# A change to a kernel

A Trainium2 kernel in Tile. Each change is traced through the code before it is run; then its result is given, and at the end why.

## The inputs

From the reference program:

~~~python
D_MODEL = 1024
BATCH = 1
SEQ = 256
DEPTH = 2
GRID_W = 64
CTX_LEN = 256
N_EVEN = (DEPTH + 1) // 2
N_ODD = DEPTH // 2
N_MOD = 9
D_FF = 2816
NORM_EPS = 1e-6
MIX_WIDTH = D_MODEL
A_WIDTH = MIX_WIDTH // 2
A_HEADS = 4
A_QK_DIM = A_WIDTH // (2 * A_HEADS)
A_V_DIM = 2 * A_QK_DIM
B_WIDTH = MIX_WIDTH - A_WIDTH
AB_IN = 3 * A_WIDTH + 3 * B_WIDTH
HY_IN = 3 * B_WIDTH
HY_ORDER = 2
HY_SHORT = 3
HY_EMB = 33
HY_BANDS = (HY_EMB - 1) // 2
HY_FILTER_HID = 64
HY_INNER = 2
HY_FILTER_STD = 0.03
HY_TARGET = 1e-2
HY_MAX_DECAY = math.log(HY_TARGET) / 0.3
HY_MIN_DECAY = math.log(HY_TARGET) / 1.5
C_WIDTH = MIX_WIDTH
C_HEADS = 16
C_HEAD_DIM = C_WIDTH // C_HEADS
NA_ROWS_MAX = 8
NA_COLS = 16
ROPE_BASE = 10000.0
QBLOCK = 128
kernel_name = 'hybrid_diffattn_hyena_natten_macaron_dit'
~~~

The reference program's inputs, by name, type and shape:

~~~text
x: float32 [1, 256, 1024]
c: float32 [1, 1024]
ctx: float32 [1, 256, 1024]
c_ctx: float32 [1024]
mod_w: float32 [2, 1024, 9216]
mod_b: float32 [2, 9216]
norm_w: float32 [2, 3, 1024]
ffn_w1: float32 [2, 2, 1024, 2816]
ffn_w3: float32 [2, 2, 1024, 2816]
ffn_w2: float32 [2, 2, 2816, 1024]
ab_w_in: float32 [1, 1024, 3072]
ab_w_out: float32 [1, 1024, 1024]
diff_lambda: float32 [1, 4, 64]
diff_subln_w: float32 [1, 128]
hy_conv_w: float32 [1, 3, 1536]
hy_conv_b: float32 [1, 1536]
hy_f_w0: float32 [1, 33, 64]
hy_f_b0: float32 [1, 64]
hy_f_w1: float32 [1, 2, 64, 64]
hy_f_b1: float32 [1, 2, 64]
hy_f_freq: float32 [1, 64]
hy_f_wout: float32 [1, 64, 2048]
hy_bias: float32 [1, 2, 512]
na_w_in: float32 [1, 1024, 3072]
na_w_out: float32 [1, 1024, 1024]
na_rpb: float32 [1, 16, 15, 31]
final_norm_w: float32 [1024]
~~~

## The kernel

This version passes the check below. Parts that the changes do not touch are left out, as marked.

~~~python
import math
from contextlib import ExitStack
import numpy as np
import concourse.bass as bass
import concourse.tile as tile
from concourse import mybir
from concourse._compat import with_exitstack
F32 = mybir.dt.float32
F32R = mybir.dt.float32r
AF = mybir.ActivationFunctionType
ALU = mybir.AluOpType
AX = mybir.AxisListType
PSUM = bass.MemoryType.PSUM
DRAM = bass.MemoryType.DRAM
P = 128
D = 1024
NDC = D // P
LAT = 256
TOK = 512
DFF = 2816
FB = 256
NFB = DFF // FB
EPS = 1e-6
LAM_INIT = 0.8 - 0.6 * math.exp(-0.3 * 0)
MAGIC = 1.5 * 2.0**23
TWO_PI = 2.0 * math.pi
PI_LO = 3.1415925
C1 = 6.28125
C2 = float(np.float32(math.floor((TWO_PI - C1) * 2.0**20) / 2.0**20))
C3 = TWO_PI - C1 - C2
NEG = -1.0e30
# ... lines 32 to 38 stand in the diff
KEPT_W = CST_W + NDC * TOK + 920
def constants():
    f32 = np.float32
    cst = np.zeros((P, CST_W), f32)
    cst[:, _CO["ident"]] = np.eye(P)
# ... lines 44 to 52 stand in the diff
    ok = (k[None] >= start[:, None]) & (k[None] < start[:, None] + 16)
    cst[:, _CO["mask"]] = np.tile(np.where(ok, 0.0, NEG), (2, 1))
    n = LAT
    t = np.linspace(0.0, 1.0, n, dtype=f32)
    w = f32(2.0 * math.pi / n) * np.arange(n, dtype=f32)
    bands = np.linspace(1e-4, 15, 16, dtype=f32)
    ang = (bands[:, None] * w[None]).astype(f32).astype(np.float64)
    tmp[:33] = np.concatenate([t[None].astype(np.float64), np.cos(ang), -np.sin(ang)])
    inv = (f32(10000.0) ** (-np.arange(16, dtype=f32) / f32(16))).astype(f32)
    tt = np.arange(n)
    pos = np.stack([tt // 64, tt % 64]).astype(f32)
    d = np.arange(P) % 64
    a = (pos[d // 32] * inv[d % 16][:, None]).astype(f32).astype(np.float64)
# ... lines 66 to 83 stand in the diff
    def tile(self, shape, dt, **kw):
        size = 4 * math.prod(shape[1:])
        if size >= 1024:
            kw["align_bytes"] = min(size & -size, 2048)
        return self.pool.tile(shape, dt, **kw)
@with_exitstack
def tile_dit(ctx: ExitStack, tc: tile.TileContext, a: dict, out: bass.AP, dbg=None):
# ... lines 91 to 103 stand in the diff
    pd = ctx.enter_context(tc.tile_pool(name="pd", bufs=2, space=PSUM))
    ps_ = ctx.enter_context(tc.tile_pool(name="ps", bufs=2, space=PSUM))
    dr = ctx.enter_context(tc.tile_pool(name="dr", bufs=1, space=DRAM))
    def pair(pool, tag, dt, name):
        t = pool.tile([P, 2, TOK], dt, tag=tag, name=name)
        return t[:, 0], t[:, 1]
    def H(dt=F32R, name="h"):
        return pair(hp, "h", dt, name)
    def G(dt=F32R, name="g"):
        return pair(gp, "g", dt, name)
    def M(dt=F32R, name="m"):
        return pair(mp, "m", dt, name)
    def T(dt=F32, w=TOK, name="t"):
        return tp.tile([P, w], dt, tag="t", name=name)
    def X(name="x"):
        return xp.tile([P, LAT], F32, tag="x", name=name)
    def PU():
        return pu.tile([P, TOK], F32, tag="u", name="pu")
    def PD():
        return pd.tile([P, TOK], F32, tag="d", name="pd")
    def PS():
        return ps_.tile([P, TOK], F32, tag="s", name="ps")
    V = nc.vector
    S = nc.scalar
    def split(hi, lo, src, eng=V):
        S.activation(hi, src, AF.Copy)
        eng.tensor_tensor(lo, src, hi.bitcast(F32), op=ALU.subtract)
    def mm3(ps, wh, wl, xh, xl, start, stop):
        nc.tensor.matmul(ps, wh, xh, start=start, stop=False)
        nc.tensor.matmul(ps, wh, xl, start=False, stop=False)
        nc.tensor.matmul(ps, wl, xh, start=False, stop=stop)
    kept = const.tile([P, KEPT_W], F32, name="kept")
    used = [0]
    def keep(w):
        used[0] += w
        return kept[:, used[0] - w : used[0]]
    cst = keep(CST_W)
    nc.sync.dma_start(cst, a["cst"])
# ... lines 142 to 148 stand in the diff
    V.memset(nhalf, -0.5)
    w0 = T(name="w0")
    nc.sync.dma_start(w0[:33, :64], a["hy_f_w0"][0])
    nc.sync.dma_start(w0[:33, 192:448], a["tmp"][:33])
    nc.sync.dma_start(w0[:64, 64:192].rearrange("p (i f) -> p i f", i=2), a["hy_f_w1"][0].rearrange("i p f -> p i f"))
# ... lines 154 to 162 stand in the diff
    V.tensor_copy(fcol, pst[:, 16:20])
    sF = keep(NDC * 38).rearrange("p (k f) -> p k f", k=NDC)
    V.memset(sF, 0.0)
    S.activation(sF[:, :, 6:8], pst[:, :16].rearrange("p (s k) -> p k s", s=2), AF.Silu)
    prow = T(name="prow")
    V.memset(prow[:, :128], 0.0)
    ROWS = {}
    r = 0
    for nm, src, n in (
        ("nw", a["norm_w"].rearrange("l i (k p) -> (l i k) p", p=P), 48),
        ("fw", a["final_norm_w"].rearrange("(k p) -> k p", p=P), 8),
        ("cw", a["hy_conv_w"].rearrange("o j (k p) -> (o j k) p", p=P), 36),
# ... lines 175 to 181 stand in the diff
    pst = PS()
    nc.tensor.transpose(pst[:, :P], prow[:, :P], ident)
    V.tensor_copy(pcol, pst[:, :P])
    def col(nm, i=0, n=1):
        return pcol[:, ROWS[nm] + i : ROWS[nm] + i + n]
    modb = keep(144).rearrange("p (l f) -> p l f", l=2)
    for l in range(2):
        mrow = T(name="mrow")
        nc.gpsimd.dma_start(mrow[:72, :P], a["mod_b"][l].rearrange("(k p) -> k p", p=P))
        pst = PS()
        nc.tensor.transpose(pst[:, :72], mrow[:72, :P], ident[:72, :72])
        V.tensor_copy(modb[:, l], pst[:, :72])
    res = [keep(TOK) for d in range(NDC)]
    modT = [keep(144).rearrange("p (k s) -> p k s", s=2) for l in range(2)]
    def raw():
        return wp.tile([P, 8, 256], F32, tag="raw", bufs=3, name="raw")
    def mod_rows(l, i, k, n, f):
        return a["mod_w"][l][P * k : P * k + P * n, D * i + f[0] : D * i + f[1]]
    def mod_finish(l, batch, sums):
        for b, i in enumerate(batch):
            V.tensor_tensor(
                modT[l][:, 8 * i : 8 * i + 8].rearrange("p (h q) s -> p h q s", h=2),
                sums(b),
                modb[:, l, 8 * i : 8 * i + 8].rearrange("p (h q) -> p h q", h=2).unsqueeze(3).to_broadcast([P, 2, 4, 2]),
# ... lines 206 to 231 stand in the diff
                                 tile_position=(0, 32 * j))
        if not last:
            return
        part = sp.tile([P, 512], F32, tag="part", bufs=1, name="part")
        S.activation(part, ps, AF.Copy)
        ps2 = PS()
        n = 4 * len(batch)
        for q in range(4):
            nc.tensor.matmul(ps2[:, n * q : n * q + n], part[:, P * q : P * q + P], sel[:, :n], start=True, stop=True)
        mod_finish(l, batch, lambda b: ps2[:, : 4 * n].rearrange("p (q b h s) -> p b h q s", q=4, h=2, s=2)[:, b])
    def mod_row(l, batch, i, k):
        mw = gp.tile([P, 2, 512], F32, tag="g", name="mw")
        nc.sync.dma_start(mw, mod_rows(l, i, k, 1, (0, D)).rearrange("p (h f) -> p h f", h=2))
# ... lines 245 to 256 left out
        ps = mod_acc["ps"]
# ... lines 258 to 269 left out
    for l, bs in ((0, ((4, 3, 5), (7, 6, 8))), (1, ((1, 0, 2), (4, 3, 5), (7, 6, 8)))):
        mod_queue += [x for b in bs for i in b for x in [(mod_row, l, b, i, k) for k in range(NDC)] + [(mod_sum, l, b, i)]]
    for x in range(len(mod_queue) - 3, -1, -1):
        if mod_queue[x][0] == mod_sum:
            mod_queue.insert(x + 2, mod_queue.pop(x))
    def mod_some(n):
        for _ in range(n):
            if mod_queue:
                f, *x = mod_queue.pop(0)
                f(*x)
    def mod_until(l, i):
        n = [x for x, m in enumerate(mod_queue) if m[1] == l and m[3] == i]
        if n:
# ... lines 283 to 317 stand in the diff
        for i in range(3):
            ps = PD()
            if i == 0:
                nc.tensor.matmul(ps[:64, :256], w0[:33, :64], w0[:33, 192:448], start=True, stop=True)
            else:
                nc.tensor.matmul(ps[:64, :256], w0[:64, 64 * i : 64 * i + 64], hid, start=True, stop=True)
            x = T(name="fx")[:64, :LAT]
            V.tensor_scalar(x, ps[:64, :256], fcol[:64, i : i + 1], freq, op0=ALU.add, op1=ALU.mult)
            n = T(name="fn")[:64, :LAT]
            V.tensor_scalar(n, x, 1.0 / TWO_PI, MAGIC, op0=ALU.mult, op1=ALU.add)
            V.tensor_scalar(n, n, MAGIC, None, op0=ALU.subtract)
            for cc in (C1, C2, C3):
                V.scalar_tensor_tensor(x, n, -cc, x, op0=ALU.mult, op1=ALU.add)
            V.tensor_scalar(x, x, PI_LO, -PI_LO, op0=ALU.min, op1=ALU.max)
            if i < 2:
                hid = T(name="hid")[:64, :LAT]
                S.activation(hid, x, AF.Sin)
        hid = T(name="hid")
        for q in range(2):
            S.activation(hid[:64, LAT * q : LAT * q + LAT], x, AF.Sin)
            S.activation(hid[64:, LAT * q : LAT * q + LAT], x, AF.Sin, scale=1.0 - 2 * q)
            V.memset(hid[64:, LAT * q : LAT * q + 1], 0.0)
        return hid
    taps = {}
    def filter_taps(o, psum, hid, wo, win, skip, tab):
        aa, bb = taps[o] = [], []
# ... lines 344 to 381 stand in the diff
        for d in range(NDC):
            q = acc if d == 0 else X("sq")
            S.activation(q, res[d][:, sl], AF.Square)
            if 0 < d < NDC - 1:
                V.tensor_tensor(acc, acc, q, op=ALU.add)
        st = PS()
        for t in range(2):
            ts_ = slice(P * t, P * t + P)
            nc.tensor.matmul(st[:, t : t + 1], acc[:, ts_], ones, start=True, stop=False)
            nc.tensor.matmul(st[:, t : t + 1], q[:, ts_], ones, start=False, stop=True)
        rs = sp.tile([P, 2], F32, tag="rs", name="rs")
        V.tensor_scalar(rs, st[:, :2], 1.0 / D, EPS, op0=ALU.mult, op1=ALU.add)
        nc.gpsimd.tensor_tensor(rs, rs, nhalf[:, :2], op=ALU.pow)
        return rs
    def token_rstd(s):
        rs = token_rs(s)
# ... lines 398 to 400 left out
        bs = sp.tile([P, LAT], F32, tag="bs", name="bs")
        S.activation(bs, bc[:, :LAT], AF.Copy)
        return bs
    class Adaln:
        def __init__(self, l, k):
            self.l, self.k, self.h, self.bs = l, k, [], {}
        def stats(self, s):
            self.bs[s] = token_rstd(s)
        def stream(self, s):
            l, k = self.l, self.k
            if s not in self.bs:
                self.stats(s)
            bs = self.bs[s]
            sl = slice(LAT * s, LAT * s + LAT)
            A = sp.tile([P, 8], F32, tag="A", name="A")
            V.scalar_tensor_tensor(A, modT[l][:, (3 * k + 1) * 8 : (3 * k + 2) * 8, s], 1.0,
                                   col("nw", (3 * l + k) * 8, 8), op0=ALU.add, op1=ALU.mult)
            for d in range(NDC):
                if len(self.h) == d:
                    self.h.append(H(name="h"))
                hi, lo = self.h[d]
                B = modT[l][:, 3 * k * 8 + d, s : s + 1]
                x = X("xr")
                V.scalar_tensor_tensor(x, res[d][:, sl], A[:, d : d + 1], bs, op0=ALU.mult, op1=ALU.mult)
                S.activation(hi[:, sl], x, AF.Identity, bias=B)
                V.scalar_tensor_tensor(lo[:, sl], x, B, hi[:, sl].bitcast(F32), op0=ALU.add, op1=ALU.subtract)
    def whalf(src, name, shape=(8, P), eng=V):
        hi = wp.tile([P, *shape], F32R, tag="whi", name=name + "h")
        lo = wp.tile([P, *shape], F32R, tag="wlo", name=name + "l")
        split(hi, lo, src, eng)
        return hi, lo
    def wload(src):
        w = raw()
        nc.sync.dma_start(w, src.rearrange("(k p) f -> p k f", p=P))
        return w
    def pieces(r):
        return [whalf(r[:, :, P * c : P * c + P], "w") for c in range(2)]
    def gates(l, i, half):
        g = sp.tile([P, 8, 2], F32, tag="gate", name="gate")
        V.tensor_scalar(g, modT[l][:, 8 * i : 8 * i + 8, :], 0.5 if half else 1.0, None, op0=ALU.mult)
        return g
    def add_gated(d, ps, g, s, o=None):
        sl = slice(LAT * s, LAT * s + LAT)
        po = sl if o is None else slice(o, o + LAT)
        V.scalar_tensor_tensor(res[d][:, sl], ps[:, po], g[:, d, s : s + 1], res[d][:, sl], op0=ALU.mult, op1=ALU.add)
    def products(outs, ws, h, sl):
        for k in range(NDC):
            for ps, (wh, wl) in zip(outs, ws):
# ... lines 449 to 456 stand in the diff
        all_ = span(streams)
        w1, w3, w2 = a["ffn_w1"][l, j], a["ffn_w3"][l, j], a["ffn_w2"][l, j]
        def up(b, c):
            parts = [span([s]) for s in streams] if b == NFB - 1 and c == 1 else [all_]
            if b == 0:
                p1, p3 = first[2 * c : 2 * c + 2]
            else:
                p1, p3 = [PD() if (b, c) == (1, 0) else PU() for _ in range(2)]
                w = [whalf(r[:, :, P * c : P * c + P], "w") for r in raws[b]]
            sg = T(name="sg")
            g = G(name="g")
            for sl in parts:
# ... lines 469 to 501 left out
        n = len(streams)
        ws = ws or ffn_first(l, j, nc.gpsimd)
        first = [PU() for _ in range(4)]
        for s in streams:
            products(first, ws, h, span([s]))
        for b in range(NFB):
            if b > 0:
                raws[b] = [wload(w[:, FB * b : FB * b + FB]) for w in (w1, w3)]
            up(b, 0)
            if b == 1:
                mods(-1)
                gate = gates(l, 6 * j + 2, True)
            if b > 0 and b % n == 0:
# ... lines 515 to 527 stand in the diff
        for s in streams:
            products(outs, ws, h, span([s]))
        for i, ps in enumerate(outs):
            emits[i // 2](i % 2, ps)
    def project_v(src, n0, h, emit, psum):
        r = wload(src[:, n0 : n0 + FB])
        ws = [whalf(r[:, 4 * kk : 4 * kk + 4], "v", (4, FB)) for kk in range(2)]
        for t in range(4):
            ps = psum()
            sl = slice(P * t, P * t + P)
            for k in range(NDC):
                wh, wl = ws[k // 4]
                mm3(ps[:, :FB], h[k][0][:, sl], h[k][1][:, sl], wh[:, k % 4], wl[:, k % 4], k == 0, k == 7)
            emit(t, ps)
    def out_project(src, ks, z, gate, streams, mods=None, after=None):
        n = len(ks)
        m = 8 // n
        for b in range(n // 2):
            w = raw().rearrange("p a b -> p (a b)").rearrange("p (k f) -> p k f", k=n)
            nc.sync.dma_start(w, src[P * ks[0] : P * ks[0] + P * n, FB * m * b : FB * m * b + FB * m].rearrange("(k p) f -> p k f", p=P))
            ws = [whalf(w[:, :, P * m * c : P * m * c + P * m], "w", (n, P * m)) for c in range(2)]
            last = after and b == n // 2 - 1
            outs = [(ws[c], i) for c in range(2) for i in range(m)]
            for ss in ([[s] for s in streams] if last else [streams]):
                sl = span(ss)
                wd = sl.stop - sl.start
                for q, ((wh, wl), i) in enumerate(outs):
                    if q % 2 == 0 or wd == TOK:
                        ps = PD()
                    o = q % 2 * LAT if wd == LAT else 0
                    cs = slice(P * i, P * i + P)
                    for k in range(n):
                        mm3(ps[:, o : o + wd], wh[:, k, cs], wl[:, k, cs], *[x[:, sl] for x in z[k]], k == 0, k == n - 1)
                    for s in ss:
                        add_gated(2 * m * b + q, ps[:, o : o + wd], gate, s, LAT * s - sl.start)
                if last:
                    after(ss[0])
            if mods:
                mods(b)
# ... lines 567 to 584 left out
    def mixer_ab(ad, mods, after):
# ... lines 586 to 591 left out
        V.tensor_reduce(lsum, lpr, axis=AX.X, op=ALU.add)
# ... lines 593 to 595 left out
        V.tensor_scalar(nlam, nlam, LAM_INIT, None, op0=ALU.subtract)
        sub8 = keep(1)
        V.tensor_scalar(sub8, col("sw"), 1.0 - LAM_INIT, None, op0=ALU.mult)
        win, wout = a["ab_w_in"][0], a["ab_w_out"][0]
        rope = T(name="rope")
# ... lines 601 to 604 left out
        def emit_qk(o):
            def emit(i, ps):
                i += o
                scale = 0.125 if i < 4 else 1.0
                hi, lo = qk[i] = G(name="qk")
                u, sw = X("u"), X("sw")
                S.activation(u, ps[:, :LAT], AF.Copy, scale=scale)
                S.activation(hi[:, LAT:], ps[:, LAT:], AF.Copy, scale=scale)
                V.scalar_tensor_tensor(lo[:, LAT:], ps[:, LAT:], scale, hi[:, LAT:].bitcast(F32), op0=ALU.mult, op1=ALU.subtract)
                V.stream_shuffle(sw, u, list(range(16, 32)) + list(range(16)))
                nc.gpsimd.tensor_tensor(u, u, cosT, op=ALU.mult)
                V.tensor_tensor(sw, sw, sinT, op=ALU.mult)
                V.tensor_tensor(u, u, sw, op=ALU.add)
                split(hi[:, :LAT], lo[:, :LAT], u)
            return emit
        vs = {}
        def emit_v(b):
            def emit(t, ps):
                if b == 0:
                    vs[t] = M(name="v")
                sl = slice(FB * b, FB * b + FB)
                split(vs[t][0][:, sl], vs[t][1][:, sl], ps[:, :FB])
            return emit
        oT = {}
        def head(hd):
# ... lines 630 to 632 left out
            for s in range(2):
                nk = 4 if s == 0 else 2
                n = P * nk
                at = [PS() for _ in range(nk // 2)]
                for qt in range(2):
                    qs = slice(LAT * s + P * qt, LAT * s + P * qt + P)
                    pss = [PU(), PU()]
                    for i in range(3):
                        for m in range(2):
                            pr = slice(64 * m, 64 * m + 64)
                            nc.tensor.matmul(pss[m][:, :n], (qh, qh, ql)[i][pr, qs], (kh, kl, kh)[i][pr, TOK - n :],
# ... lines 644 to 646 left out
                    V.tensor_tensor(s1[:, 3:4], s1[:, 2:3], nlam, op=ALU.mult)
                    S.activation(e1[:, :n], e1[:, :n], AF.Copy, scale=s1[:, 3:4])
                    V.scalar_tensor_tensor(e0[:, :n], e0[:, :n], s0[:, 2:3], e1[:, :n], op0=ALU.mult, op1=ALU.add)
                    transposed(at, e0, nk, qt)
                po = PU()
# ... lines 652 to 658 stand in the diff
                ch = o + i
                w0, w1, w2 = (col("cw", 12 * j + ch) for j in range(3))
                y = T(name="cv")
                S.activation(y, ps, AF.Identity, scale=w1, bias=col("cb", ch))
                y3 = y.rearrange("p (s t) -> p s t", s=2)
                p3 = ps.rearrange("p (s t) -> p s t", s=2)
# ... lines 665 to 747 stand in the diff
            for i, hd in enumerate(hds):
                q = T(name="sq")
                S.activation(q, oT[hd], AF.Square)
                for t in range(4):
                    nc.tensor.matmul(st[:, 4 * i + t : 4 * i + t + 1], q[:, P * t : P * t + P], ones, start=True, stop=True)
            n = 4 * len(hds)
            rs = sp.tile([P, 16], F32, tag="rs16", name="rs16")
            V.tensor_scalar(rs[:, :n], st[:, :n], 1.0 / P, EPS, op0=ALU.mult, op1=ALU.add)
            nc.gpsimd.tensor_tensor(rs[:, :n], rs[:, :n], nhalf[:, :n], op=ALU.pow)
            for i, hd in enumerate(hds):
                bc = PS()
                for t in range(4):
                    k = 4 * i + t
                    nc.tensor.matmul(bc[:, P * t : P * t + P], rs[:, k : k + 1].to_broadcast([P, P]), ident, start=True, stop=True)
                x = T(name="on")
# ... lines 763 to 808 stand in the diff
        rpb = a["na_rpb"]
        mask = cst[:, _CO["mask"]].unsqueeze(1).to_broadcast([P, 6, 64])
        z, qs, ks, vs = [], {}, {}, {}
        def turned(x):
            return x.rearrange("p (r c) -> p r c", r=4)[:, :, ::-1]
        def project_q(half):
            qt_ = gp.tile([P, 2, 2, LAT], F32R, tag="g", name="q")
            qs[half] = [(qt_[:, i, 0], qt_[:, i, 1]) for i in range(2)]
            def emit(i, ps):
                u = X("u")
                S.activation(turned(u), ps[:, :LAT].rearrange("p (r c) -> p r c", r=4), AF.Copy, scale=0.125)
                split(*qs[half][i], u)
# ... lines 821 to 824 left out
        def project_vs(half):
            vt = vs[half] = [(mp, fp)[half % 2].tile([P, 2, 4, 2, 64], F32R, tag="mf"[half % 2], name="v") for _ in range(2)]
            def emit(t, ps):
# ... lines 828 to 830 left out
        def position(hd):
            b = T(name="bias")[:, :384]
            b3 = b.rearrange("p (e c) -> p e c", e=6)
            for r2 in range(2):
                src = bass.AP(tensor=rpb.tensor, offset=hd * 465 + (5 - r2) * 31 - 48, ap=[[1, 64], [31, 6], [1, 64]])
# ... lines 836 to 838 left out
        def scores(half, i):
# ... lines 840 to 842 left out
            for qt in range(2):
# ... lines 844 to 846 left out
                for x, y, n in ((qh, kh, 0), (qh, kl, 1), (ql, kh, 2)):
                    for m in range(2):
                        pr = slice(64 * m, 64 * m + 64)
# ... lines 850 to 861 left out
        def values(half, i, es):
            vt = vs[half]
            po = PU()
            for m in range(2):
                at = [PS() for _ in range(2)]
# ... lines 867 to 887 left out
        gate = gates(1, 5, False)
# ... lines 889 to 905 left out
    def final():
        rs = token_rs(0)
        ob = [G(F32, name="ob") for _ in range(2)]
        ps = [[PU() for _ in range(2)] for _ in range(2)]
        for d in range(NDC):
            x = X("fin")
            S.activation(x, res[d][:, :LAT], AF.Copy, scale=col("fw", d))
            for t in range(2):
                nc.tensor.transpose(ps[t][d // 4][:, P * (d % 4) : P * (d % 4) + P], x[:, P * t : P * t + P], ident)
        for hf in range(2):
            for t in range(2):
                if t:
                    V.tensor_scalar(ob[t][hf], ps[t][hf], rs[:, t : t + 1], None, op0=ALU.mult)
                else:
                    S.activation(ob[t][hf], ps[t][hf], AF.Copy, scale=rs[:, t : t + 1])
                nc.sync.dma_start(out[0, P * t : P * t + P, 512 * hf : 512 * hf + 512], ob[t][hf])
    def tap(nm):
        if dbg and nm in dbg["taps"]:
            for d in range(NDC):
                nc.sync.dma_start(dbg["taps"][nm][d], res[d])
# ... lines 926 to 953 stand in the diff
        def f(s):
            if s == 0:
                mod_until(l, 3 * k)
            ads[l, k].stream(s)
        return f
    def mods(ns, first=None, until=None):
        def f(b, part=0):
            if b < 0:
                if first:
                    mod_until(*first)
            elif b < NFB - 2:
                mod_some(ns[part])
# ... lines 966 to 985 left out
def kernel(**inputs):
# ... lines 987 to 1000 left out
    for i, (shape, dtype) in enumerate(_OUTS):
        dt = _mybir.dt.from_np(_np.dtype(dtype))
        outs.append(nc.dram_tensor(f"out_{i}_dram", shape, dt, kind="ExternalOutput").ap())
# ... lines 1004 to 1008 left out
~~~

## The check

Each version is built for the chip and then run in the instruction-level simulator with its race detector on. The run must end, and the outputs must be finite and agree with the reference within bounds. A version can fail by a data race, a semaphore race, a deadlock, NaN or inf, wrong values, a read of memory that it has not written, or a refusal by the build. The simulator fills memory that was never written with NaN and refuses most reads of bytes that still belong to an earlier tile. Tile gives a tile its slot at its first write; tiles of one tag take their slots in the order in which the code first writes them, while other ready work may be reordered; a deadlock over slots is found when the kernel is built.

## Change 1, to the kernel above

~~~diff
--- before.py
+++ after.py
@@ -32,7 +32,7 @@
 NT = 10
 _CO = {}
 _n = 0
-for _name, _w in (("ident", 128), ("sel", 8), ("row", 63), ("wf", 3), ("mask", 64)):
+for _name, _w in (("ident", 128), ("sel", 8), ("row", 63), ("mask", 64)):
     _CO[_name] = slice(_n, _n + _w)
     _n += _w
 CST_W = _n
@@ -44,9 +44,6 @@
     tmp = np.zeros((P, 256), f32)
     cst[:, _CO["sel"]] = np.tile(np.eye(32)[:, :8], (4, 1))
     cst[:, _CO["row"]] = np.arange(63) == 31
-    wf = np.full((P, 3), 2.0 / 512)
-    wf[0] = 1.0 / 512, 2.0 / 512, 0.0
-    cst[:, _CO["wf"]] = wf
     c = 63 - np.arange(64)
     start = np.clip(c - 8, 0, 48)
     k = np.arange(64)
@@ -66,18 +63,17 @@
     rope = np.zeros((P, 2 * n), f32)
     rope[:, :n] = np.cos(a)
     rope[:, n:] = np.sin(a) * np.where((d % 32) < 16, -1.0, 1.0)[:, None]
-    tf = np.outer(np.arange(n), np.arange(n)) % 512
-    th = tf * (2.0 * math.pi / 512)
-    fc = np.cos(th)
-    fs = -np.sin(th)
-    fs[:, 0] = (-1.0) ** np.arange(n)
+    at = np.concatenate([np.arange(0, n, 2), np.arange(1, n, 2)])
+    th = np.outer(at, 2 * np.arange(P) + 1) % 1024 * (2.0 * math.pi / 1024)
+    fc, fs = np.cos(th), -np.sin(th)
+    sg = np.repeat([1.0, -1.0], P)[:, None]
+    halves = lambda m: m.reshape(2, P, -1).transpose(1, 0, 2).reshape(P, -1)
+    dft = np.concatenate([halves(fc), halves(fs), fc.T, fs.T, (sg * fc).T, (-sg * fs).T], 1).astype(f32)
     lo = math.log(1e-2) / 1.5
     hi = math.log(1e-2) / 0.3
     deltas = np.abs(np.linspace(lo, hi, 512, dtype=f32))
     win = np.exp((-t[:, None] * deltas[None]).astype(f32).astype(np.float64))
-    rows = lambda m: m.reshape(2, P, -1).transpose(1, 0, 2).reshape(P, -1)
-    dft = np.concatenate([rows(fc), rows(fs), rows(fs.T)], 1).astype(f32)
-    return {"cst": cst, "rope": rope, "tmp": tmp, "dft": dft, "win": rows(win).astype(f32)}
+    return {"cst": cst, "rope": rope, "tmp": tmp, "dft": dft, "win": halves(win[at] / 256).astype(f32)}
 class _Pool:
     def __init__(self, pool):
         self.pool = pool
@@ -91,13 +87,13 @@
     nc = tc.nc
     dbg = dbg or {}
     const = ctx.enter_context(tc.tile_pool(name="const", bufs=1))
-    wp = _Pool(ctx.enter_context(tc.tile_pool(name="wp", bufs=4)))
+    wp = _Pool(ctx.enter_context(tc.tile_pool(name="wp", bufs=3)))
     hp = _Pool(ctx.enter_context(tc.tile_pool(name="hp", bufs=8)))
     gp = _Pool(ctx.enter_context(tc.tile_pool(name="gp", bufs=10)))
     mp = _Pool(ctx.enter_context(tc.tile_pool(name="mp", bufs=6)))
     fp = _Pool(ctx.enter_context(tc.tile_pool(name="fp", bufs=3)))
+    tb = _Pool(ctx.enter_context(tc.tile_pool(name="tb", bufs=3)))
     tp = _Pool(ctx.enter_context(tc.tile_pool(name="tp", bufs=NT)))
-    mwp = _Pool(ctx.enter_context(tc.tile_pool(name="mwp", bufs=2)))
     xp = _Pool(ctx.enter_context(tc.tile_pool(name="xp", bufs=6)))
     sp = _Pool(ctx.enter_context(tc.tile_pool(name="sp", bufs=2)))
     pu = ctx.enter_context(tc.tile_pool(name="pu", bufs=4, space=PSUM))
@@ -142,7 +138,6 @@
     ident = cst[:, _CO["ident"]]
     sel = cst[:, _CO["sel"]]
     row = cst[:, _CO["row"]]
-    wf = cst[:, _CO["wf"]]
     ones = keep(1)
     V.memset(ones, 1.0)
     nhalf = keep(32)
@@ -154,9 +149,9 @@
     crow = T(name="crow")
     V.memset(crow[:20, :P], 0.0)
     for s, src in enumerate((a["c"].rearrange("o (k p) -> (o k) p", p=P), a["c_ctx"].rearrange("(k p) -> k p", p=P))):
-        nc.gpsimd.dma_start(crow[8 * s : 8 * s + 8, :P], src)
-    for r, src in ((16, a["hy_f_b0"]), (17, a["hy_f_b1"][0]), (19, a["hy_f_freq"])):
-        nc.gpsimd.dma_start(crow[r : r + src.shape[0], :64], src)
+        nc.scalar.dma_start(crow[8 * s : 8 * s + 8, :P], src)
+    for r, src in ((16, a["hy_f_b0"]), (17, a["hy_f_b1"][0, 0:1]), (18, a["hy_f_b1"][0, 1:2]), (19, a["hy_f_freq"])):
+        nc.scalar.dma_start(crow[r : r + 1, :64], src)
     pst = PS()
     nc.tensor.transpose(pst[:, :20], crow[:20, :P], ident[:20, :20])
     fcol = keep(4)
@@ -175,7 +170,7 @@
         ("cb", a["hy_conv_b"].rearrange("o (k p) -> (o k) p", p=P), 12),
         ("sw", a["diff_subln_w"], 1),
     ):
-        nc.gpsimd.dma_start(prow[r : r + n, : src.shape[1]], src)
+        (nc.scalar if nm == "nw" else nc.gpsimd).dma_start(prow[r : r + n, : src.shape[1]], src)
         ROWS[nm] = r
         r += n
     pcol = keep(P)
@@ -206,26 +201,16 @@
                 op=ALU.add,
             )
     mod_acc = {}
-    mod_rest = {}
-    def mod_load(l, i, g, mws=None):
-        mws = mws or [gp.tile([P, 2, 512], F32, tag="g", name="mw") for _ in range(2)]
-        for c in range(2):
-            k0 = 4 * (g % 2) + 2 * c
-            nc.sync.dma_start(mws[c], mod_rows(l, i, k0, 2, (512 * (g // 2), 512 * (g // 2) + 512)).rearrange("(k p) f -> p k f", p=P))
-        return mws
-    mwa = [mwp.tile([P, 8, 2, 512], F32, tag="mw", name="mw") for _ in range(2)]
-    def mod_ahead(n, l, i):
-        for g in range(4):
-            mod_rest[i, g] = mod_load(l, i, g, [mwa[g // 2][:, 4 * n + 2 * (g % 2) + c] for c in range(2)])
     def mod_group(l, batch, i, g):
         u = 2 * batch.index(i) + g // 2
         first, last = u == 0 and g % 2 == 0, u == 2 * len(batch) - 1 and g % 2 == 1
         if first:
             mod_acc["ps"] = PS()
         ps = mod_acc["ps"]
-        mws = mod_rest.pop((i, g), None) or mod_load(l, i, g)
-        for c, mw in enumerate(mws):
+        for c in range(2):
             k0 = 4 * (g % 2) + 2 * c
+            mw = gp.tile([P, 2, 512], F32, tag="g", name="mw")
+            nc.sync.dma_start(mw, mod_rows(l, i, k0, 2, (512 * (g // 2), 512 * (g // 2) + 512)).rearrange("(k p) f -> p k f", p=P))
             for k in range(2):
                 j = 2 * c + k
                 nc.tensor.matmul(ps[32 * j : 32 * j + 32], sF[:, k0 + k, 6 - 2 * u : 38 - 2 * u], mw[:, k], start=first, stop=last,
@@ -283,35 +268,32 @@
             mod_some(n[-1] + 1)
     TR = [[dr.tile([P, 512], F32, name=f"TR{o}{f}") for f in range(2)] for o in range(2)]
     TI = [[dr.tile([P, 512], F32, name=f"TI{o}{f}") for f in range(2)] for o in range(2)]
-    TN = [dr.tile([1, 512], F32, name=f"TN{o}") for o in range(2)]
     def load_x(s):
         xin = raw().rearrange("p a b -> p (a b)").rearrange("p (t c) -> p t c", t=2)
         nc.sync.dma_start(xin, a[("x", "ctx")[s]][0].rearrange("(t p) c -> p t c", p=P))
-        return xin
-    def take_x(s, xin):
         for d in range(NDC):
             pst = PU()
             for t in range(2):
                 nc.tensor.transpose(pst[:, P * t : P * t + P], xin[:, t, P * d : P * d + P], ident)
             S.activation(res[d][:, LAT * s : LAT * s + LAT], pst[:, :LAT], AF.Copy)
-    def tables(n, hi, lo):
-        for i in range(n):
+    def tables(first, n, hi, lo):
+        for i in range(first, first + n):
             r = T(name="dftr")
             nc.sync.dma_start(r, a["dft"][:, 512 * i : 512 * i + 512])
             split(hi(i), lo(i), r)
     def filter_tables():
-        wo = mp.tile([P, 2, TOK], F32, tag="m", name="wo")
-        src = a["hy_f_wout"][0].rearrange("j (o i c) -> j o i c", o=2, i=2)
-        for i in range(2):
-            nc.scalar.dma_start(wo[64 * i : 64 * i + 64], src[:, :, i])
+        wo = M(F32, name="wo")
+        for o in range(2):
+            for i in range(2):
+                nc.sync.dma_start(wo[o][64 * i : 64 * i + 64], a["hy_f_wout"][0][:, 1024 * o + 512 * i : 1024 * o + 512 * i + 512])
         win = fp.tile([P, 2, TOK], F32, tag="f", name="win")
-        nc.scalar.dma_start(win, a["win"].rearrange("p (a c) -> p a c", a=2))
+        nc.sync.dma_start(win, a["win"].rearrange("p (a c) -> p a c", a=2))
         skip = M(F32, name="skip")
         for o in range(2):
             nc.gpsimd.dma_start(skip[o][0:1], a["hy_bias"][0][o : o + 1])
-        tab = [pair(fp, "f", F32R, "tab") for _ in range(2)]
-        tables(2, lambda i: tab[i][0], lambda i: tab[i][1])
-        return [wo[:, 0], wo[:, 1]], [win[:, 0], win[:, 1]], skip, tab
+        tab = pair(fp, "f", F32R, "tab")
+        tables(0, 1, lambda i: tab[0], lambda i: tab[1])
+        return wo, [win[:, 0], win[:, 1]], skip, tab
     def filter_hidden(w0):
         freq = fcol[:64, 3:4]
         hid = None
@@ -344,38 +326,32 @@
         for t in range(2):
             for q, ls in enumerate((aa, bb)):
                 ps = psum()
-                nc.tensor.matmul(ps, hid[:, LAT * q + P * t : LAT * q + P * t + P], wo[o], start=True, stop=True)
+                nc.tensor.matmul(ps, hid[:, LAT * q + t : LAT * q + LAT : 2], wo[o], start=True, stop=True)
                 y = T(name="smdf")
                 V.tensor_tensor(y, ps, win[t], op=ALU.mult)
                 if t == 0 and q == 0:
-                    V.tensor_tensor(y[0:1], y[0:1], skip[o][0:1], op=ALU.add)
+                    V.scalar_tensor_tensor(y[0:1], skip[o][0:1], 1.0 / 256, y[0:1], op0=ALU.mult, op1=ALU.add)
                 hl_ = M(name="flt")
                 split(*hl_, y)
                 ls.append(hl_)
-    def filter_spectra(o, fs, psum, tab):
-        v4 = lambda x: x.rearrange("p (t f) -> p t f", t=2)
-        (ch, cl), (sh, sl_) = [(v4(x), v4(y)) for x, y in tab]
-        aa, bb = taps[o]
-        for f in fs:
-            sl = slice(P * f, P * f + P)
-            pr = psum()
-            pi = psum()
-            for t in range(2):
-                mm3(pr, ch[:, t, sl], cl[:, t, sl], *aa[t], t == 0, t == 1)
-            for t in range(2):
-                mm3(pi, sh[:, t, sl], sl_[:, t, sl], *bb[t], t == 0, t == 1)
-            tr, ti = T(name="tr"), T(name="ti")
-            S.activation(tr, pr, AF.Copy, scale=wf[:, f : f + 1])
-            S.activation(ti, pi, AF.Copy, scale=wf[:, 2 - f : 3 - f])
-            if f == 0:
-                pn = psum()
-                for t in range(2):
-                    mm3(pn, sh[:, t, sl], sl_[:, t, sl], *aa[t], t == 0, t == 1)
-                tn = T(name="tn")[0:1]
-                S.activation(tn, pn[0:1], AF.Copy, scale=wf[0:1, f : f + 1])
-                nc.scalar.dma_start(TN[o], tn)
-            nc.scalar.dma_start(TR[o][f], tr)
-            nc.scalar.dma_start(TI[o][f], ti)
+    def butterfly(psum, tab, ev, od):
+        (th, tl), (e, o) = tab, (psum(), psum())
+        mm3(o, th[:, 1], tl[:, 1], *od, True, True)
+        mm3(e, th[:, 0], tl[:, 0], *ev, True, True)
+        x, y = T(name="bo"), T(name="bs")
+        S.activation(x, o, AF.Copy)
+        V.tensor_tensor(y, e, x, op=ALU.add)
+        return e, x, y
+    def filter_spectra(o, parts, psum, tab):
+        tabs = [[x.rearrange("p (i t f) -> p i t f", i=2, t=2)[:, i] for x in tab] for i in range(2)]
+        for i in parts:
+            e, x, y = butterfly(psum, tabs[i], *taps[o][i])
+            if i == 0:
+                V.tensor_tensor(x, e, x, op=ALU.subtract)
+            else:
+                V.tensor_tensor(x, x, e, op=ALU.subtract)
+            for f, v in enumerate((y, x)):
+                nc.scalar.dma_start((TR, TI)[i][o][f], v)
     def token_rs(s):
         sl = slice(LAT * s, LAT * s + LAT)
         acc = X("acc")
@@ -449,8 +425,8 @@
                 mm3(ps[:, sl], wh[:, k], wl[:, k], h[k][0][:, sl], h[k][1][:, sl], k == 0, k == NDC - 1)
     def span(streams):
         return slice(LAT * streams[0], LAT * streams[-1] + LAT)
-    def ffn_first(l, j, eng=V, rs=None):
-        r1, r3 = rs or [wload(a[nm][l, j][:, :FB]) for nm in ("ffn_w1", "ffn_w3")]
+    def ffn_first(l, j, eng=V):
+        r1, r3 = [wload(a[nm][l, j][:, :FB]) for nm in ("ffn_w1", "ffn_w3")]
         return [whalf(r[:, :, P * c : P * c + P], "w", eng=eng) for c in range(2) for r in (r1, r3)]
     def ffn(l, j, streams, ad, mods, after, ws=None):
         h = ad.h
@@ -515,13 +491,14 @@
                 down(range(b - n, b))
             up(b, 1)
         down((NFB - 1,))
-    def project(src, n0, n, h, emit, psum, streams=(0, 1)):
+    def project(src, n0, n, h, emit, psum, streams=(0, 1), after=lambda: None):
         for b in range(n // 2):
             ws = pieces(wload(src[:, n0 + FB * b : n0 + FB * b + FB]))
             for c in range(2):
                 ps = psum()
                 products([ps], [ws[c]], h, span(streams))
                 emit(2 * b + c, ps)
+                after()
     def project_first(src, n0s, h, emits, streams=(0, 1)):
         ws = [w for n0 in n0s for w in pieces(wload(src[:, n0 : n0 + FB]))]
         outs = [PU() for _ in ws]
@@ -652,7 +629,7 @@
                 hs = slice(P * hd, P * hd + P)
                 weighted(po, at, nk, lambda kt: [x[:, hs] for x in vs[kt + 4 - nk]])
                 S.activation(oT[hd][:, LAT * s : LAT * s + LAT], po[:, :LAT], AF.Copy)
-        VX = {k: [dr.tile([P, TOK], F32, name=f"{k}{t}") for t in range(4)] for k in ("hv", "hx", "hz")}
+        HX = dr.tile([P, 4, TOK], F32, name="HX")
         X2 = [dr.tile([P, TOK], F32, name=f"X2{i}") for i in range(4)]
         def emit_hy(o):
             def emit(i, ps):
@@ -665,83 +642,104 @@
                 V.scalar_tensor_tensor(y3[:, :, 1:], p3[:, :, :255], w0, y3[:, :, 1:], op0=ALU.mult, op1=ALU.add)
                 V.scalar_tensor_tensor(y3[:, :, :255], p3[:, :, 1:], w2, y3[:, :, :255], op0=ALU.mult, op1=ALU.add)
                 if 4 <= ch < 8:
-                    nc.sync.dma_start(X2[ch - 4], y)
+                    nc.gpsimd.dma_start(X2[ch - 4], y)
                     return
                 pst = PS()
                 for t in range(4):
-                    nc.tensor.transpose(pst[:, P * t : P * t + P], y[:, P * t : P * t + P], ident)
+                    nc.tensor.transpose(pst[:, P * t : P * t + P], y[:, LAT * (t // 2) + t % 2 : LAT * (t // 2) + LAT : 2], ident)
                 cs = slice(P * (ch % 4), P * (ch % 4) + P)
+                if ch >= 8:
+                    for s in range(2):
+                        if ch == 8:
+                            tokens[0, s] = [mp.tile([P, 2, TOK], F32R, tag="m", name="vy") for _ in range(2)]
+                        split(*[x[:, :, cs] for x in tokens[0, s]], pst[:, LAT * s : LAT * s + LAT].rearrange("p (t c) -> p t c", t=2))
+                    return
                 yt = T(name="cvt")
                 S.activation(yt, pst, AF.Copy)
-                for t in range(4):
-                    nc.sync.dma_start(VX["hv" if ch >= 8 else "hx"][t][:, cs], yt[:, P * t : P * t + P])
+                nc.gpsimd.dma_start(HX[:, :, cs], yt.rearrange("p (t c) -> p t c", t=4))
             return emit
-        tf = {}
+        tf, tokens, zb = {}, {}, []
         def load_filters(o):
             for f in range(2):
                 tf[o, f] = pair(fp, "f", F32, "tf")
                 nc.gpsimd.dma_start(tf[o, f][0], TR[o][f])
                 nc.gpsimd.dma_start(tf[o, f][1], TI[o][f])
-        tokens = {}
-        def load_tokens(src, s):
-            sp_ = tokens[src, s] = [mp.tile([P, 2, TOK], F32R, tag="m", name="vy") for _ in range(2)]
-            for t in range(2):
-                x = T(name="hv")
-                nc.sync.dma_start(x, VX[src][2 * s + t])
-                split(sp_[0][:, t], sp_[1][:, t], x)
+        def spectrum(o, s):
+            xs = tokens[o, s]
+            xr, xi = [butterfly(PU, tabs[i], *[[x[:, t] for x in xs] for t in range(2)]) for i in range(2)]
+            V.tensor_tensor(xr[1], xr[0], xr[1], op=ALU.subtract)
+            V.tensor_tensor(xi[1], xi[1], xi[0], op=ALU.subtract)
+            yield
+            ys = []
+            for f in range(2):
+                (tr, ti), r, i = tf[o, f], (xr[2], xr[1])[f], (xi[2], xi[1])[f]
+                u1, u2 = T(name="u1"), T(name="u2")
+                V.tensor_tensor(u1, r, tr, op=ALU.mult)
+                V.tensor_tensor(u2, i, ti, op=ALU.mult)
+                V.tensor_tensor(u1, u1, u2, op=ALU.subtract)
+                V.tensor_tensor(r, r, ti, op=ALU.mult)
+                V.tensor_tensor(i, i, tr, op=ALU.mult)
+                V.tensor_tensor(r, r, i, op=ALU.add)
+                ys += [u1, r]
+                yield
+            if o == 0:
+                rl, il, rh, ih = ys
+                c, d = T(name="c"), T(name="d")
+                V.tensor_tensor(c, rl, rh, op=ALU.add)
+                V.tensor_tensor(d, il, ih, op=ALU.subtract)
+                V.tensor_tensor(rl, rl, rh, op=ALU.subtract)
+                V.tensor_tensor(il, il, ih, op=ALU.add)
+                ys = [c, d, rl, il]
+                yield
+            y = spectra[o, s] = [G(name="y") for _ in range(4)]
+            for g, x in zip(y, ys):
+                split(*g, x)
+            yield
         spectra = {}
-        def spectrum(psum, src, s, o):
-            if (src, s) not in tokens:
-                load_tokens(src, s)
-            sp_ = tokens[src, s]
-            y = spectra[o, s] = []
-            for f in range(2):
-                sl = slice(P * f, P * f + P)
-                pr, pi = psum(), psum()
-                for i, ps in ((0, pr), (1, pi)):
-                    for t in range(2):
-                        mm3(ps, th[i][:, t, sl], tl[i][:, t, sl], sp_[0][:, t], sp_[1][:, t], t == 0, t == 1)
-                tr, ti = tf[o, f]
-                tn_ = tn[o] if f == 0 else tr
-                yf = []
-                for x0, x1_, op in ((tr, ti, ALU.subtract), (ti, tn_, ALU.add)):
-                    u1, u2 = T(name="u1"), T(name="u2")
-                    V.tensor_tensor(u1, pr, x0, op=ALU.mult)
-                    V.tensor_tensor(u2, pi, x1_, op=ALU.mult)
-                    V.tensor_tensor(u1, u1, u2, op=op)
-                    g = (G, H)[s](name="y")
-                    split(*g, u1)
-                    yf.append(g)
-                y.append(yf)
-        def conv1(s, pinv=PS):
+        def conv1(s):
             y = spectra[0, s]
+            xs = tokens[1, s] = [mp.tile([P, 2, TOK], F32R, tag="m", name="vy") for _ in range(2)]
             for t in range(2):
                 sl = slice(P * t, P * t + P)
-                ps = pinv()
-                for f in range(2):
-                    mm3(ps, th[0][:, f, sl], tl[0][:, f, sl], *y[f][0], f == 0, False)
-                    mm3(ps, th[2][:, f, sl], tl[2][:, f, sl], *y[f][1], False, f == 1)
+                ps = PS()
+                for i in range(2):
+                    mm3(ps, inv[0][i][0][:, sl], inv[0][i][1][:, sl], *y[2 * t + i], i == 0, i == 1)
                 x = T(name="hx")
-                nc.sync.dma_start(x, VX["hx"][2 * s + t])
+                nc.gpsimd.dma_start(x, HX[:, 2 * s + t])
                 V.tensor_tensor(x, x, ps, op=ALU.mult)
-                nc.sync.dma_start(VX["hz"][2 * s + t], x)
-        zb = []
-        def conv2(s, pinv=PS):
+                split(xs[0][:, t], xs[1][:, t], x)
+        def conv2(s, chs):
             y = spectra[1, s]
             sl = slice(LAT * s, LAT * s + LAT)
-            for ch in range(4):
+            for ch in chs:
                 cs = slice(P * ch, P * ch + P)
-                ps = pinv()
+                ps = PS()
                 for f in range(2):
-                    (rh, rl), (ih, il) = y[f]
-                    mm3(ps[:, :LAT], rh[:, cs], rl[:, cs], th[0][:, f], tl[0][:, f], f == 0, False)
-                    mm3(ps[:, :LAT], ih[:, cs], il[:, cs], th[2][:, f], tl[2][:, f], False, f == 1)
+                    for i in range(2):
+                        mm3(ps[:, :LAT], *[v[:, cs] for v in y[2 * f + i]], *inv[f][i], f == 0 and i == 0, f == 1 and i == 1)
                 x = X("x2")
-                nc.sync.dma_start(x, X2[ch][:, sl])
-                V.tensor_tensor(x, x, ps[:, :LAT], op=ALU.mult)
+                nc.gpsimd.dma_start(x, X2[ch][:, sl])
+                x3 = x.rearrange("p (a t) -> p a t", t=2)
+                V.tensor_tensor(x3, x3, ps[:, :LAT].rearrange("p (t a) -> p a t", t=2), op=ALU.mult)
                 if s == 0:
-                    zb.append(H(name="z"))
-                split(zb[ch][0][:, sl], zb[ch][1][:, sl], x)
+                    zb.append(mp.tile([P, 2, TOK], F32R, tag="m", name="zb"))
+                split(zb[ch][:, 0, sl], zb[ch][:, 1, sl], x)
+        def convolutions():
+            for o in range(2):
+                load_filters(o)
+                for s in range(2):
+                    yield from spectrum(o, s)
+                    if o == 0:
+                        conv1(s)
+                        yield
+                    else:
+                        for i in range(2):
+                            conv2(s, (2 * i, 2 * i + 1))
+                            yield
+        hyena = convolutions()
+        def step(n=1):
+            for _ in range(n):
+                next(hyena, None)
         za = []
         def norms(hds):
             st = PS()
@@ -763,46 +761,35 @@
                 V.scalar_tensor_tensor(x, oT[hd], sub8, bc, op0=ALU.mult, op1=ALU.mult)
                 za.append(G(name="z"))
                 split(*za[hd], x)
-        project_first(win, (0, 512), h, (emit_qk(0), emit_qk(4)))
-        project(win, 1536, 2, h, emit_hy(0), PD)
-        project(win, 768, 2, h, emit_qk(6), PD)
-        project_v(win, 1024, h, emit_v(0), PU)
+        tab = [tb.tile([P, 2, TOK], F32R, tag="tb", name="tab") for i in range(3)]
+        tables(0, 3, lambda i: tab[i][:, 0], lambda i: tab[i][:, 1])
+        tabs = [[tab[0][:, x].rearrange("p (i t f) -> p i t f", i=2, t=2)[:, i] for x in range(2)] for i in range(2)]
+        inv = [[[tab[1 + f][:, x, LAT * i : LAT * i + LAT] for x in range(2)] for i in range(2)] for f in range(2)]
+        project_first(win, (2560, 2816), h, (emit_hy(8), emit_hy(10)))
+        for n0, emit in ((1536, emit_hy(0)), (1792, emit_hy(2)), (0, emit_qk(0)), (512, emit_qk(4))):
+            project(win, n0, 2, h, emit, PD, after=step)
+        project_v(win, 1024, h, emit_v(0), PD)
+        step(2)
         head(0)
-        project(win, 2816, 2, h, emit_hy(10), PD)
-        project(win, 2560, 2, h, emit_hy(8), PD)
+        step()
+        project(win, 2048, 2, h, emit_hy(4), PD, after=step)
         head(1)
-        load_tokens("hv", 0)
-        project(win, 256, 2, h, emit_qk(2), PD)
-        load_tokens("hv", 1)
-        project(win, 1792, 2, h, emit_hy(2), PD)
+        step()
+        norms((0, 1))
+        project(win, 256, 2, h, emit_qk(2), PD, after=step)
+        project(win, 768, 2, h, emit_qk(6), PD, after=step)
+        project(win, 2304, 2, h, emit_hy(6), PD, after=step)
         project_v(win, 1280, h, emit_v(1), PD)
-        tab = [wp.tile([P, 2, TOK], F32R, tag=("whi", "wlo", "wlo")[i], name="tab") for i in range(3)]
-        tables(3, lambda i: tab[i][:, 0], lambda i: tab[i][:, 1])
-        th, tl = [[t[:, x].rearrange("p (t f) -> p t f", t=2) for t in tab] for x in range(2)]
-        tn = pair(fp, "f", F32, "tn")
-        for o in range(2):
-            nc.gpsimd.dma_start(tn[o][1:], TR[o][0][1:])
-            nc.gpsimd.dma_start(tn[o][0:1], TN[o])
-        norms((0, 1))
+        step(2)
         head(2)
-        project(win, 2048, 2, h, emit_hy(4), PD)
+        step()
         head(3)
-        load_filters(0)
-        project(win, 2304, 2, h, emit_hy(6), PD)
-        spectrum(PU, "hv", 0, 0)
+        step(99)
         norms((2, 3))
-        conv1(0)
-        spectrum(PU, "hv", 1, 0)
-        load_filters(1)
-        conv1(1)
-        spectrum(PU, "hz", 0, 1)
-        spectrum(PU, "hz", 1, 1)
-        conv2(0)
-        conv2(1)
         gate = gates(0, 5, False)
-        out_project(wout, range(4), za, gate, [0, 1])
+        out_project(wout, range(4, 8), [(x[:, 0], x[:, 1]) for x in zb], gate, [0, 1])
         mods(-1)
-        out_project(wout, range(4, 8), zb, gate, [0, 1], None, after)
+        out_project(wout, range(4), za, gate, [0, 1], None, after)
     def mixer_c(ad, mods, after):
         win, wout = a["na_w_in"][0], a["na_w_out"][0]
         h = ad.h
@@ -926,28 +913,27 @@
     both = [0, 1]
     none = lambda *b: None
     ads = {(l, k): Adaln(l, k) for l in range(2) for k in range(3)}
-    xin = load_x(0)
+    load_x(0)
+    mod_some(1)
+    load_x(1)
+    ads[0, 0].stats(0)
+    mod_some(1)
+    ads[0, 0].stats(1)
+    hid = filter_hidden(w0)
+    mod_some(1)
+    mod_some(1)
+    mod_some(1)
     flt = filter_tables()
-    mod_ahead(0, 0, 1)
-    cin = load_x(1)
-    mod_ahead(1, 0, 0)
-    hid = filter_hidden(w0)
-    take_x(0, xin)
-    mod_some(2)
-    take_x(1, cin)
-    ads[0, 0].stats(0)
-    ads[0, 0].stats(1)
     filter_taps(0, PU, hid, *flt)
-    mod_some(2)
+    mod_some(1)
     filter_taps(1, PU, hid, *flt)
+    mod_some(1)
+    mod_some(1)
     filter_spectra(0, (0,), PU, flt[-1])
-    mod_some(1)
+    first = ffn_first(0, 0)
+    ads[0, 0].stream(0)
     filter_spectra(0, (1,), PU, flt[-1])
-    mod_some(1)
-    first = ffn_first(0, 0)
     filter_spectra(1, (0,), PU, flt[-1])
-    mod_some(2)
-    ads[0, 0].stream(0)
     filter_spectra(1, (1,), PU, flt[-1])
     ads[0, 0].stream(1)
     def then(l, k):
~~~

### Trace

1. The diff, hunk by hunk.
- `_CO` drops `wf`, so `CST_W` goes from 266 to 263.
- `constants()` gets new `dft` columns (half-shifted frequencies, even and odd rows apart), and `win` is permuted and divided by 256.
- Pools: `wp` goes from 4 to 3 bufs, `mwp` (2 tiles of 32 KiB) goes, and `tb` (3 tiles of 4 KiB) comes.
- The small loads of `crow` and `prow` move between queues.
- The `mod_ahead` prefetch is removed; `mod_group` loads into tag "g".
- `TN` goes, `take_x` is folded into `load_x`, and `tables` gets a start index.
- `wo` becomes an M pair; `filter_taps` uses stride-2 columns; `filter_spectra` uses `butterfly`.
- `ffn_first` loses `rs`; `project` gains `after`.
- In mixer_ab, `HX` replaces `VX`, tokens are split directly from PSUM, and `hyena` is a generator advanced by `step`. The project order and the final out_project order change.
- The prologue is reordered.

2. Tables. `halves(fc)` and `halves(fs)` are 256 columns each, and the four transposed blocks are 256 each, so 1536 = 3 x 512. `tables(0, 3, ...)` reads columns 0 to 1535, in bounds. With θ' = π − θ the high half has cos nθ' = ±cos nθ, so its real part is E − O and its imaginary part is O − E. The lines `V.tensor_tensor(x, e, x, op=ALU.subtract)` and `V.tensor_tensor(x, x, e, op=ALU.subtract)` give these. The inverse needs 1/256 per frequency, which `win[at] / 256` and the `1.0 / 256` on `skip` supply. Closed.

3. Is `butterfly` legal? `o` and `e` are separate PSUM tiles. `S.activation(x, o, AF.Copy)` moves one to SBUF, so the adds and subtracts have one PSUM input each, which is what the Trainium skill's PSUM page demands of VectorE. Each tile gets its own start and stop. Closed.

4. Does `wp` with 3 bufs deadlock? `ffn_first` and `project_first` make four "whi" tiles, and `products` visits all four for each k. The fourth "whi" needs the first one's slot. The first is released by its own 8 x 2 matmuls per stream, into its own PSUM tile `first[0]` or `outs[0]`, and none of them reads the fourth weight. Ready matmuls of later k may be scheduled ahead of those that wait, so there is no cycle. The raw tag has 3 slots and holds two tiles here. Closed as slower only.

5. Space. "tb" adds 12288 bytes, "whi" and "wlo" lose 8192, and `mwp` loses 65536. Added as simultaneous slots, the printed pools with `mwp` exceed a partition in the passing version too, so the total cannot be formed from these lines. The static growth is negative.

6. Tag "m" in the prologue, 6 slots: `wo`, `skip` and four taps of o = 0 fill them. The taps of o = 1 take the slots of `skip` (last read by their first `y`), of `wo` (last read by their matmuls into PU), and of the o = 0 taps. `filter_spectra(0, ...)`, which frees the last of these, reads nothing of o = 1. No cycle.

7. The first order of convolution. Tokens for ch 8 to 11 are split at `project_first(win, (2560, 2816), ...)`, with rows even then odd, matching `at`. `ys` becomes c = rl + rh, d = il − ih, rl − rh, il + ih. `conv1` uses `y[2 * t + i]` with `inv[0][i]` columns 128t to 128t + 127, which is the even and odd output of step 2. `c` and `d` are formed before `rl` and `il` are overwritten. Closed.

8. When does each `next` run? For o = 0 and one s, the yields are: butterflies (1), f = 0 (2), f = 1 (3), combine (4), split (5), conv1 (6). So s = 0 uses steps 1 to 6 and s = 1 uses 7 to 12. For o = 1, s = 0 there is no combine: butterflies 13, f = 0 14, f = 1 15, split 16, `conv2(0, (0, 1))` 17, `conv2(0, (2, 3))` 18.

9. When does the calling code take those steps? `project(..., 2, ...)` has one b and two c, so it calls `after()` twice, each after `emit`. Four projects (1536, 1792, 0, 512) take steps 1 to 8. `step(2)` after `project_v` takes 9 and 10. `step()` after `head(0)` takes 11. Project 2048 takes 12 and 13. `step()` after `head(1)` takes 14. Project 256 takes 15 and 16. Project 768 takes 17 and 18. Project 2304 takes 19 and 20.

10. Is `HX` written before conv1? `HX[:, :, cs]` for ch 0 to 3 is written before steps 1 to 4, and conv1(0) is step 6, conv1(1) step 12. Closed. `tf[1, f]` is loaded at step 13 from DRAM written in the prologue. Closed.

11. Is `X2` written before conv2? Its only writer is `nc.gpsimd.dma_start(X2[ch - 4], y)` for ch 4 to 7. Project 2048 with `emit_hy(4)` writes `X2[0]` and `X2[1]` ahead of steps 12 and 13. Step 17 reads these two, which closes. Project 2304 with `emit_hy(6)` writes `X2[2]` and `X2[3]`, ahead of steps 19 and 20. Step 18 runs `conv2(0, (2, 3))`, whose `nc.gpsimd.dma_start(x, X2[ch][:, sl])` reads `X2[2][:, 0:256]` and `X2[3][:, 0:256]`.

12. Could that read still get the data? Step 18 is issued by the second `after()` of `project(win, 768, 2, h, emit_qk(6), PD, after=step)`, the code line before `project(win, 2304, ...)`. Dependencies are taken from program order, so the later store is ordered after the read, not before it. The `X2` tiles are created fresh at the head of mixer_ab and have no other writer. The read therefore finds DRAM that nothing has written. In the passing code all of `conv2` came after project 2304.

13. Recount to exclude an off-by-one. Calls before project 768: 8 + 2 + 1 + 2 + 1 + 2 = 16. Yields before the second conv2 half: 6 + 6 + 4 + 1 = 17. The 18th call runs it, and that is the second call in project 768. Only one extra call earlier or later would be needed to change this, and none is printed.

14. Remaining slots, tag "m" in mixer_ab: tokens[0] 4, tokens[1,0] 2, `vs` 4, tokens[1,1] 2, `zb` 4. tokens[1,1] waits for step 13's matmuls, `zb[0]` and `zb[1]` for step 19's, and `zb[2]` and `zb[3]` for `head(3)`. None of those awaits the waiting tile, since the conv2 matmuls and products live in PS and "x". No cycle is found, and tag "g" likewise drains.

15. Weighing. The mathematics, operands and slot orders close. The certain fault, on every schedule, is the read of `X2[2]` and `X2[3]` at step 18 ahead of their first write. If such a read were let through, NaN would follow by way of `zb`; the unwritten read itself comes first. The forecast is a read of memory never written.

Verdict before the run: it reads memory that it has not written, or goes out of bounds (chance of passing: 4 in 100).

### Result

The version produced NaN or inf.

~~~text
NonfiniteError: X22_3512 has 32768 nan elements, 100%
~~~

## Trying a fix

Steps 11 to 13 of the trace found this fault. `X22_3512` is `X2[2]`, whose [P, 256] half for s = 0 holds 128 x 256 = 32768 elements, all NaN. The repair must put both stores of `emit_hy(6)` ahead of the 18th `next`; swapping two projects does so and leaves the step count alone.

~~~diff
--- before.py
+++ after.py
@@ -778,6 +778,6 @@
         norms((0, 1))
         project(win, 256, 2, h, emit_qk(2), PD, after=step)
+        project(win, 2304, 2, h, emit_hy(6), PD, after=step)
         project(win, 768, 2, h, emit_qk(6), PD, after=step)
-        project(win, 2304, 2, h, emit_hy(6), PD, after=step)
         project_v(win, 1280, h, emit_v(1), PD)
         step(2)
~~~

`emit` runs before `after()`, so `X2[2]` is stored before call 17 and `X2[3]` before call 18, which reads both. Heads 2 and 3 still follow project 768. In tag "g", two `za`, two `qk` and four `y` make 8, and `qk` 6 and 7 make 10. `zb` still waits for tag "m" while holding "x" slots, at most four beside `u` and `sw`. The risk is a slot cycle in left-out lines, or wrong values that the NaN hid. Chance of passing: 84 in 100.

The patched version passed the check.

The run confirms that both `X2` stores now precede call 18 and that the build accepts the order; the patched version was not run on a chip. The patch cures the fault: project 2304 now takes calls 17 and 18, project 768 calls 19 and 20. It keeps the whole change, and gives up only the place of project 768's matmuls beside `conv2` for s = 0. Dropping `after=step` from project 768 would also order the stores first, untested.

## Why change 1 failed

Tile takes dependencies from program order: a read that the code issues ahead of a buffer's only store does not wait for it, and the store waits for the read. For a generator, that order is set by the `next` call that runs each stage. Before the change, `conv2` stood as plain calls after every project, so no count of calls mattered.

A chip (not run) would multiply by whatever the DRAM held, so nothing would make its result right.

The trace in hindsight. Step 11 decided it, with the counts of steps 8 and 9, which recount correctly.

Step 13 is false in "Only one extra call earlier or later would be needed to change this". One call more puts call 18 at the first `after()` of 768, still before both stores. One call fewer puts it at the first `after()` of 2304, after `X2[2]` but before `X2[3]`. Two fewer calls are needed.

Step 15 and the verdict have the right read but the wrong kind of failure: the run reported the NaN fill, at `X2[2]` itself and not by way of `zb`.

The message settles that the build gave a program, so the slot doubts of steps 4, 6 and 14 and the space doubt of step 5 did not stop it. The patched version passed, so in its order the check found no second fault behind the first.

To carry over. When a generator is advanced by calls spread over other code, number its yields against those calls and check that the code writes every buffer a stage reads, here each `X2` tile, ahead of that read.
